# A change to a kernel

A Trainium2 kernel in raw Bass. Each change is traced through the code before it is run; then its result is given, and at the end why.

## The inputs

From the reference program:

~~~python
D_MODEL = 1024
BATCH = 1
SEQ = 256
DEPTH = 2
CHUNK = 64
QBLK = 128
HEAD_DIM = 64
NORM_EPS = 1e-6
A_HEADS = 4
A_QK_WIDTH = A_HEADS * 2 * HEAD_DIM
A_VDIM = 2 * HEAD_DIM
A_WIDTH = A_HEADS * A_VDIM
B_HEADS = 8
B_WIDTH = B_HEADS * HEAD_DIM
C_HEADS = 8
C_KV_HEADS = 2
C_GROUP = C_HEADS // C_KV_HEADS
C_WIDTH = C_HEADS * HEAD_DIM
C_KV_WIDTH = C_KV_HEADS * HEAD_DIM
WINDOW = 128
WIN_CHUNKS = WINDOW // CHUNK
D_HEADS = 8
D_WIDTH = D_HEADS * HEAD_DIM
D_LEFT_CHUNKS = 8
D_BAND = (D_LEFT_CHUNKS + 1) * CHUNK
REL_MAX = 256
REL_SIZE = REL_MAX + CHUNK
EVEN_SPLITS = (A_QK_WIDTH, A_QK_WIDTH, A_WIDTH, A_WIDTH, B_WIDTH, B_WIDTH, B_WIDTH, B_WIDTH, B_HEADS)
ODD_SPLITS = (C_WIDTH, C_KV_WIDTH, C_KV_WIDTH, C_WIDTH, D_WIDTH, D_WIDTH, D_WIDTH, D_WIDTH)
P_EVEN = sum(EVEN_SPLITS)
P_ODD = sum(ODD_SPLITS)
MIX_EVEN = A_WIDTH + B_WIDTH
MIX_ODD = C_WIDTH + D_WIDTH
N_MIXERS = 2
ROPE_THETA = 500000.0
EPS = 1e-6
A_HEADS_2 = 16
A_KV_HEADS = 4
A_HEAD_DIM = 64
B_V = 64
def setup_inputs(seed=0):
    out = dict(first_inputs(seed))
    for name, value in second_inputs(seed + 1).items():
        if name != "x":
            out[name + "_2"] = value
    return out
def setup_inputs(seed=0):
    import zlib
    import numpy as np
    out = dict(_drawn_inputs(seed))
    spreads = {}
    factors = {'a_lambda_k2': 5.091,
     'c_q_norm_g': 2.712,
     'c_sinks': 5.803,
     'd_q_norm_g': 3.039,
     'd_k_norm_g': 3.623,
     'b_q_norm_2': 8.0,
     'b_kv_norm_2': 8.0,
     'final_norm_2': 2.856}
    for name, (base, spread) in spreads.items():
        noise = np.random.default_rng([zlib.crc32(name.encode()), seed]).standard_normal(out[name].shape)
        drawn = base * np.exp(spread * noise) if base else spread * noise
        out[name] = jnp.asarray(drawn.astype(out[name].dtype))
    for name, factor in factors.items():
        out[name] = (out[name] * factor).astype(out[name].dtype)
    return out
~~~

## The kernel

This version passes the check below. Parts that the changes do not touch are left out, as marked.

~~~python
import math
from contextlib import ExitStack
import numpy as np
import concourse.bass as bass
from concourse import mybir
from concourse.alu_op_type import AluOpType as ALU
F32 = mybir.dt.float32
F32R = mybir.dt.float32r
I32 = mybir.dt.int32
ACT = mybir.ActivationFunctionType
AX = mybir.AxisListType
P = 128
SEQ = 256
T = SEQ // P
DM = 1024
KC = DM // P
HD = 64
# ... lines 18 to 21 left out
N_EVEN, N_ODD, N_DSA, N_MLA = 4104, 3328, 2120, 672
Q_LORA, KV_LORA, ROPE = 384, 256, 32
Q_UP, KV_UP = 1536, 2048
FF_BLOCKS = 8
TOPK = 64
BLOCK = 512
# ... lines 28 to 30 left out
R_LAM, R_FB, R_SINK, R_FREQ = 0, 256, 264, 272
ROW_PARAMS = R_FREQ + 24
def weight_units():
    units, first = [], {}
    def columns(stage, matrix, kind, start, end, width, kc=KC, split=1, row=0):
        first.setdefault(stage, len(units))
        for c in range(start, end, width):
            w = min(width, end - c)
            units.append((matrix, kind, row, kc, c, w, [(i * (w // split), w // split) for i in range(split)]))
    for start, end in ((4096, N_EVEN), (0, 512), (512, 1024), (1024, 1536), (2048, 2560), (2560, 3072), (3072, 3584),
                       (1536, 2048), (3584, 4096)):
        columns("even_in", "even_in", "z", start, end, BLOCK)
    columns("even_out", "even_out", "x", 0, DM, BLOCK)
# ... lines 44 to 51 stand in the diff
        for b in range(FF_BLOCKS + 1):
            if b < FF_BLOCKS:
                units.append((f"up{m}", "up", 0, KC, b * BLOCK, BLOCK, [(0, 256), (256, 256)]))
            if b:
                units.append((f"down{m}", "down", 4 * (b - 1), 4, 0, DM, [(0, DM)]))
    mlp(0)
    columns("mla_in_rest", "mla_in", "z", 512, N_MLA, BLOCK)
# ... lines 59 to 64 left out
def program(nc, w, x_in, gain_rows, row_params, positions, rel_band, final_gain, out, upto=99):
    units, first = weight_units()
    mm_after, act_after, dve_after, pair_of = [], [], [], []
    mm = act_n = dve_n = blocks = 0
    block_evacs = []
    for _, kind, _, _, _, _, parts in units:
# ... lines 71 to 84 left out
    def w_view(u):
        matrix, _, row, kc, c, n, _ = units[u]
        return w[matrix][row * P:(row + kc) * P, c:c + n].rearrange("(k p) n -> p k n", p=P)
    ctx = ExitStack()
    with ctx:
        def sb(name, shape, dt=F32):
            return ctx.enter_context(nc.sbuf_tensor(name, shape, dt))
        def sem(name):
            return ctx.enter_context(nc.semaphore(name))
# ... lines 94 to 117 left out
        R_WIDTH = [2, 32, 8, 2, 20, 2, 2, 2, 4, 2, 2, 32, 32]
        ms = [sb(f"ms{i}", [P, n]) for i, n in enumerate(R_WIDTH)]
        rstd = [sb(f"rstd{i}", [P, n]) for i, n in enumerate(R_WIDTH)]
# ... lines 121 to 124 left out
        with both:
            def sa(name, shape, dt=F32):
                return both.enter_context(nc.sbuf_tensor(name, shape, dt))
# ... lines 128 to 141 left out
            wi = sa("wi", [P, T, 8])
# ... lines 143 to 146 left out
        with mlpb:
            def sm(name, shape, dt=F32):
                return mlpb.enter_context(nc.sbuf_tensor(name, shape, dt))
# ... lines 150 to 154 left out
        bank = [ctx.enter_context(nc.psum_tensor(f"bank{i}", [P, BLOCK], F32)) for i in range(8)]
# ... lines 156 to 160 left out
        mm_done, evac_act, evac_dve = sem("mm_done"), sem("evac_act"), sem("evac_dve")
# ... lines 162 to 170 left out
        rstd_ready = [sem(f"rstd_ready{i}") for i in range(13)]
        squares_ready, squares_read = sem("squares_ready"), sem("squares_read")
        act_order, dve_order, pool_order = sem("act_order"), sem("dve_order"), sem("pool_order")
# ... lines 174 to 183 left out
        roped, ki_staged, index_turned, index_ready = sem("roped"), sem("ki_staged"), sem("index_turned"), sem("index_ready")
        logits_done, logits_relu, logits_added = sem("logits_done"), sem("logits_relu"), sem("logits_added")
        mla_roped, kr_staged = sem("mla_roped"), sem("kr_staged")
# ... lines 187 to 191 left out
        for name, (chunks, _, _) in TURNS.items():
            turn_base[name] = n
            n += (chunks + 1) // 2
        X_READY = {"odd": (evac_dve, dve_after[first["even_out"] + 1]), "dsa": (evac_dve, dve_after[first["odd_out"] + 1]),
# ... lines 196 to 200 left out
        z_odd = z[:, 0:T * N_ODD].rearrange("p (t n) -> p t n", t=T)
        z_dsa = z[:, 0:T * N_DSA].rearrange("p (t n) -> p t n", t=T)
        z_mla = tab[:, 0:T * N_MLA].rearrange("p (t n) -> p t n", t=T)
        q_full = z[:, 0:T * Q_UP].rearrange("p (t n) -> p t n", t=T)
# ... lines 205 to 212 left out
        qiT = tab[:, 512:1536].rearrange("p (i q) -> p i q", i=4)
        kiT = tab[:, 1536:1792]
        score = tab[:, 1792:2176]
        rl = tab[:, 2304:3072].rearrange("p (i q) -> p i q", i=2)
# ... lines 217 to 219 left out
        def load_unit(e, u, i=None, per=0):
            matrix, kind, row, kc, c, n, _ = units[u]
# ... lines 222 to 232 left out
            else:
                step = per // 2 if kind == "up" else per
                cols = w[matrix][:, bass.ds(i * (step * n) + c, n)]
                e.dma_start(dst, cols.rearrange("(k p) n -> p k n", p=P)).then_inc(raw_loaded[slot], 16)
        def split_hi(e, u, i=None, per=0):
            if u >= len(units):
                return
            slot, size = u % 2, units[u][3] * units[u][5]
            if i is None:
                e.wait_ge(raw_loaded[slot], 16 * (u // 2 + 1))
                if u >= 2:
                    e.wait_ge(mm_done, mm_after[u - 2])
            else:
                e.wait_ge(raw_loaded[slot], i * (8 * per) + 16 * (u // 2 + 1))
                e.wait_ge(mm_done, i * (mm_after[u - 2 + per] - mm_after[u - 2]) + mm_after[u - 2])
            e.activation(w_hi[slot][:, 0:size], raw[slot][:, 0:size], ACT.Copy).then_inc(hi_split, 1)
        def split_lo_half(e, u, half):
            slot, size = u % 2, units[u][3] * units[u][5] // 2
            cols = slice(half * size, (half + 1) * size)
            e.wait_ge(hi_split, u + 1)
            ins = e.tensor_tensor(w_lo[slot][:, cols], raw[slot][:, cols], w_hi[slot][:, cols].bitcast(F32), ALU.subtract)
            if half:
                ins.then_inc(lo_split, 1)
        def split_lo(e, u, i=None, per=0):
            if u >= len(units):
                return
            slot, size = u % 2, units[u][3] * units[u][5]
            e.wait_ge(hi_split, u + 1 if i is None else i * per + (u + 1))
            e.tensor_tensor(w_lo[slot][:, 0:size], raw[slot][:, 0:size], w_hi[slot][:, 0:size].bitcast(F32),
                            ALU.subtract).then_inc(lo_split, 1)
# ... lines 263 to 276 left out
        def turn_act(e, name):
            chunks, gain, g0 = TURNS[name]
            if X_READY.get(name, (None,))[0] is evac_dve:
                e.wait_ge(mm_done, x_mm_done(name))
            for c in range(chunks):
                if c % 2 == 0:
                    e.wait_ge(turned, turn_base[name] + c // 2 + 1)
                scale = turn_scale(gain, g0 + c)
                ins = e.activation(h_hi[:, c, :], bank[4 + c // 2][:, (c % 2) * SEQ:(c % 2 + 1) * SEQ], ACT.Copy, scale=scale)
                if c % 2 or c == chunks - 1:
                    ins.then_inc(hi_turned, 1)
        def turn_dve(e, name):
            chunks, gain, g0 = TURNS[name]
            for c in range(chunks):
                if c % 2 == 0:
                    e.wait_ge(hi_turned, turn_base[name] + c // 2 + 1)
                scale = turn_scale(gain, g0 + c)
                ins = e.scalar_tensor_tensor(out=h_lo[:, c, :], in0=bank[4 + c // 2][:, (c % 2) * SEQ:(c % 2 + 1) * SEQ],
                                             scalar=scale, in1=h_hi[:, c, :].bitcast(F32), op0=ALU.mult, op1=ALU.subtract)
                if c % 2 or c == chunks - 1:
                    ins.then_inc(lo_turned, 1)
        def wait_turned(e, name):
            e.wait_ge(lo_turned, turn_base[name] + (TURNS[name][0] + 1) // 2)
        def unit_pe(e, u, i=None, per=0, chunk0=0, fresh=None):
            _, kind, _, kc, _, n, parts = units[u]
# ... lines 302 to 305 left out
            for b, (c0, cn) in enumerate(parts):
                j = pair_of[u] + b
                if j >= 2:
                    a, d = block_evacs[j - 2]
                    if i is None:
                        wait_from(e, evac_act, a)
                        wait_from(e, evac_dve, d)
                    else:
                        a1, d1 = block_evacs[j - 2 + per]
                        assert a1 - a in (0, per) and d1 - d == per
                        e.wait_ge(evac_act, i * per + a)
                        e.wait_ge(evac_dve, i * per + d)
                for t in range(T):
                    dst = bank[2 * (j % 2) + t][:, 0:cn]
                    for k in range(kc):
                        if fresh and t == 0 and b == 0:
                            e.wait_ge(lo_turned, turn_base[fresh] + (chunk0 + k) // 2 + 1)
# ... lines 323 to 327 left out
        def unit_eighths_pe(e, u, e0, e1):
            n, j = units[u][5], pair_of[u]
            hi = w_hi[u % 2][:, 0:KC * n].rearrange("p (k n) -> p k n", k=KC)
            lo = w_lo[u % 2][:, 0:KC * n].rearrange("p (k n) -> p k n", k=KC)
            if e0 == 0:
                e.wait_ge(lo_split, u + 1)
                a, d = block_evacs[j - 2]
                wait_from(e, evac_act, a)
                wait_from(e, evac_dve, d)
            for piece in range(e0, e1):
                t = piece // 4
                dst = bank[2 * (j % 2) + t][:, 0:n]
                for k in range(2 * (piece % 4), 2 * (piece % 4) + 2):
                    h, l = h_hi[:, k, t * P:(t + 1) * P], h_lo[:, k, t * P:(t + 1) * P]
                    e.matmul(dst, h, hi[:, k, :], start=(k == 0), stop=False)
                    e.matmul(dst, h, lo[:, k, :], start=False, stop=False)
                    last = e.matmul(dst, l, hi[:, k, :], start=False, stop=(k == KC - 1))
            if e1 == 8:
                last.then_inc(mm_done, 1)
# ... lines 347 to 349 left out
        def unit_z_act(e, u, dst, scale, i=None, per=0):
            for b, (c0, cn) in enumerate(units[u][6]):
                j = pair_of[u] + b
                e.wait_ge(mm_done, mm_value(u, b, i, per))
                c = units[u][4] + c0 if i is None else i * (per * units[u][5]) + (units[u][4] + c0)
                e.activation(dst[:, 0, bass.ds(c, cn)], bank[2 * (j % 2)][:, 0:cn], ACT.Copy, scale=scale).then_inc(evac_act, 1)
        def unit_z_dve(e, u, dst, scale, i=None, per=0):
            for b, (c0, cn) in enumerate(units[u][6]):
                j = pair_of[u] + b
                e.wait_ge(mm_done, mm_value(u, b, i, per))
                c = units[u][4] + c0 if i is None else i * (per * units[u][5]) + (units[u][4] + c0)
                e.tensor_scalar(dst[:, 1, bass.ds(c, cn)], bank[2 * (j % 2) + 1][:, 0:cn], scale, None, ALU.mult).then_inc(evac_dve, 1)
        def unit_x_dve(e, u):
# ... lines 363 to 365 left out
            e.tensor_tensor(x[:, 1, c:c + BLOCK], bank[2 * (j % 2) + 1][:, :], x[:, 1, c:c + BLOCK], ALU.add).then_inc(evac_dve, 1)
        class Order:
            def __init__(self, e, s):
                self.e, self.s, self.n = e, s, 0
            def after(self, ins):
                ins.then_inc(self.s, 1)
                self.n += 1
                self.e.wait_ge(self.s, self.n)
        def x_squares_act(e, r):
            for t in range(T):
                ins = e.activation(mix[:, t, :], x[:, t, :], ACT.Square, scale=DM ** -0.5, accum_out=ms[r][:, t:t + 1])
            ins.then_inc(ms_ready[r], 1)
        def guess_act(e, order, r, count=1):
            n = R_WIDTH[r]
            e.wait_ge(ms_ready[r], count)
            order.after(e.activation(r_log[:, 0:n], ms[r][:, :], ACT.Ln, bias=eps[:, 0:1]))
            e.activation(rstd[r][:, :], r_log[:, 0:n], ACT.Exp, scale=-0.5).then_inc(guess_ready[r], 1)
        def newton_dve(e, order, r, square=None):
            n = R_WIDTH[r]
            y, tmp = rstd[r][:, :], r_tmp[:, 0:n]
            e.wait_ge(guess_ready[r], 1)
            order.after(e.tensor_scalar(ms[r][:, :], ms[r][:, :], EPS, None, ALU.add))
            order.after(e.tensor_tensor(tmp, y, y, ALU.mult))
            order.after(e.tensor_tensor(tmp, tmp, ms[r][:, :], ALU.mult))
            order.after(e.tensor_scalar(tmp, tmp, -0.5, 1.5, ALU.mult, ALU.add))
            if square is None:
                e.tensor_tensor(y, y, tmp, ALU.mult).then_inc(rstd_ready[r], 1)
            else:
                order.after(e.tensor_tensor(y, y, tmp, ALU.mult))
                e.tensor_tensor(square, y, y, ALU.mult).then_inc(rstd_ready[r], 1)
# ... lines 396 to 428 left out
        def qk_evac_mla_act(e, g, p):
# ... lines 430 to 432 left out
            e.activation(qkT[p][0:96, 512:1024], bank[1][0:96, :], ACT.Copy).then_inc(qk_ready, 1)
        def scores_pe(e, g, p, mla=False):
# ... lines 435 to 446 left out
        def row_max_dve(e, g, p, biases, scale=1.0, sink=None):
# ... lines 448 to 459 left out
            if sink is not None:
# ... lines 461 to 465 left out
                e.tensor_tensor(sink_e[p][:, :].rearrange("p (c t) -> p c t", c=2), neg_max[p][:, :].rearrange("p (c t) -> p c t", c=2),
                                sink, ALU.add).then_inc(max_done, 1)
# ... lines 468 to 511 left out
        def inv_sum_dve(e, g, p, sink=False):
            e.wait_ge(probs_done, plus(g, 1))
            wait_from(e, heads_out, plus(g, -1))
            if sink:
                e.tensor_tensor(row_sum[p][:, :], row_sum[p][:, :], sink_e[p][:, :], ALU.add).then_inc(sink_sum, 1)
# ... lines 517 to 571 left out
        SLOTS = {"AB": [(4, 2)] * 4 + [(3, 1)] * 3 + [(4, 0)], "CD": [(3, 1)] * 7 + [(4, 0)]}
        SPLITS = {"AB": {0: 1, 2: 2, 3: 3, 4: 4, 6: 5}, "CD": {0: 1, 2: 2, 4: 3, 6: 4}}
        def slot_pieces(kinds, n, which):
            at = sum(sum(s) for s in SLOTS[kinds][:n]) + (SLOTS[kinds][n][0] if which else 0)
            end, pieces = at + SLOTS[kinds][n][which], []
# ... lines 577 to 589 left out
        def _(sp):
# ... lines 591 to 596 left out
            def stream(u0, count, trips=0, per=2):
                if trips:
                    with sp.Fori(0, trips) as i:
                        for j in range(per):
                            load_unit(sp, u0 + j, i, per)
                else:
                    for j in range(count):
                        load_unit(sp, u0 + j)
            stream(2, first["even_out"] + 2 - 2)
            if upto >= 2:
                stream(first["odd_in"], 2)
                sp.wait_ge(max_done, PAIRS["B"] + 4)
                sp.dma_start(tab[:, 2048:4096], rel_band.rearrange("p h j -> p (h j)")).then_inc(band_loaded, 16)
                stream(first["odd_in"] + 2, 8)
# ... lines 611 to 618 stand in the diff
                u = first[f"mlp{m}"]
                stream(u + 1, 12, trips=3, per=4)
                stream(u + 13, 3)
                if m == 0:
                    stream(u + 16, 1)
                    if upto >= 5:
                        stream(first["mla_in"], first["mlp1"] + 1 - first["mla_in"])
# ... lines 626 to 631 left out
            else:
                sp.wait_ge(*X_READY[{1: "odd", 2: "dsa", 3: "mlp0", 4: "mla", 5: "mlp1"}[upto]])
# ... lines 634 to 637 left out
        def _(pool):
# ... lines 639 to 662 left out
            def stage_static(kinds):
                for kind, i, g in static_pairs(kinds):
                    q, rq, k, rk = static_pair(kind, i)
                    if i == 0:
                        pool.wait_ge(rstd_ready[STATS[kind]], 1)
# ... lines 668 to 670 left out
            def gate_first(v, gate_unit, g0, heads_done, count, gain=None):
                th, gt = v[:, :, 0:512], v[:, :, g0:g0 + 512]
                pool.wait_ge(tanh_first, count)
                pool.wait_ge(evac_dve, dve_after[gate_unit])
                order.after(pool.tensor_scalar(th, th, 1.0, None, ALU.add))
                order.after(pool.tensor_tensor(th, th, gt, ALU.mult))
                if gain is not None:
                    heads = th.rearrange("p t (h d) -> p t h d", h=4)
                    pool.wait_ge(rstd_ready[gain], 1)
# ... lines 680 to 698 left out
            pool.tensor_tensor(bias_d[:, :, :], bias_d[:, :, :], chunked[:, :].unsqueeze(1).to_broadcast([P, 8, SEQ]),
                               ALU.add).then_inc(tables, 1)
# ... lines 701 to 704 left out
            pool.wait_ge(roped, 1)
            pool.wait_ge(qk_turned, PAIRS["S"])
            pool.tensor_copy(staging(ks[0]), z_dsa[:, :, 2048:2112].unsqueeze(2).to_broadcast([P, T, 2, HD])).then_inc(ki_staged, 1)
            pool.wait_ge(index_turned, 1)
            pool.wait_ge(roped, 2)
            def stage_sparse(g, p, i):
                stage_wait_pool(pool, g)
                pool.tensor_copy(staging(qs[p]), heads2(z_dsa, i * HD, 512))
                pool.tensor_copy(staging(ks[p]), heads2(z_dsa, (i >> 2) * HD + 1024, P)).then_inc(staged, 1)
# ... lines 714 to 718 left out
            pool.wait_ge(mla_roped, 1)
            for p in range(2):
                kbuf = ks_mla[p].rearrange("p (c t d) -> p c t d", c=2, t=T)
# ... lines 722 to 727 stand in the diff
                    dst = buf.rearrange("p (c t d) -> p c t d", c=2, t=T)[:, :, :, 0:n]
                    src = full[:, :, bass.ds(i * (2 * step), 2 * step)].rearrange("p t (c s) -> p c t s", c=2)[:, :, :, 0:n]
                    last = pool.tensor_copy(dst, src)
# ... lines 731 to 735 left out
        def _(pe):
            pe.wait_ge(consts, 1)
            pe.wait_ge(rows_loaded, 16)
            pe.transpose(bank[0][:, 0:GAIN_ROWS], mix[0:GAIN_ROWS, 0, 0:P], ident[0:GAIN_ROWS, 0:GAIN_ROWS]).then_inc(gains_turned, 1)
            pe.wait_ge(x_loaded, 16)
            turn_pe(pe, "even", x)
            def project(u0, count, trips=0, chunk0=0, fresh=None):
                if trips:
                    with pe.Fori(0, trips) as i:
                        for j in range(2):
                            unit_pe(pe, u0 + j, i, 2, chunk0)
                else:
                    for j in range(count):
                        unit_pe(pe, u0 + j, chunk0=chunk0, fresh=None if j else fresh)
# ... lines 750 to 818 left out
            unit_pe(pe, first["odd_in"], fresh="odd")
            unit_pe(pe, first["odd_in"] + 1)
            unit_pe(pe, first["odd_in"] + 2)
            static_attention("CD")
            unit_pe(pe, first["odd_out"], fresh="odd_mix")
            unit_pe(pe, first["odd_out"] + 1)
# ... lines 825 to 832 stand in the diff
                    pe.transpose(bank[4 + i // 2][:, (i % 2) * SEQ + t * P:(i % 2) * SEQ + (t + 1) * P],
                                 z_dsa[:, t, 1536 + P * i:1536 + P * (i + 1)], ident[:, :])
            pe.wait_ge(ki_staged, 1)
# ... lines 836 to 849 stand in the diff
                turn(pe, first_pair, 0)
                turn(pe, first_pair + 1, 1)
                scores_pe(pe, first_pair, 0, mla)
                def step(g, p, value_before, scores=True, turns=True):
                    if scores:
                        scores_pe(pe, plus(g, 1), 1 - p, mla)
# ... lines 856 to 874 left out
            def mlp(m):
# ... lines 876 to 896 left out
                def down(v, b, i=None, begins=False, ends=False):
# ... lines 898 to 903 left out
                    for c in range(4):
                        for t in range(T):
                            uh, ul = u_hi[b % 2][:, c, t * P:(t + 1) * P], u_lo[b % 2][:, c, t * P:(t + 1) * P]
                            for half in range(2):
                                dst = bank[4 + 2 * t + half][:, :]
                                cols = slice(half * BLOCK, (half + 1) * BLOCK)
# ... lines 910 to 933 left out
            pe.wait_ge(evac_act, act_after[u - 1])
            pe.wait_ge(evac_dve, dve_after[u - 1])
# ... lines 936 to 948 left out
        def _(act):
# ... lines 950 to 964 left out
            def project(u0, count, dst, scale, trips=0):
                if trips:
                    with act.Fori(0, trips) as i:
                        for j in range(2):
                            split_hi(act, u0 + j + 1, i, 2)
                            unit_z_act(act, u0 + j, dst, scale, i, 2)
                else:
                    for j in range(count):
                        split_hi(act, u0 + j + 1)
                        unit_z_act(act, u0 + j, dst, scale)
# ... lines 975 to 980 stand in the diff
                qk_evac_act(act, pairs[0][2], 0, scales(pairs[0][0]))
                for n, (kind, i, g) in enumerate(pairs):
                    if n in SPLITS[kinds]:
                        split_hi(act, FIRST_FILL[kinds] + SPLITS[kinds][n])
# ... lines 985 to 996 left out
            def squares_act(v, c0, n, unit, at):
                act.wait_ge(evac_act, act_after[unit])
                act.wait_ge(evac_dve, dve_after[unit])
                act.activation(mix[:, :, at:at + n], v[:, :, c0:c0 + n], ACT.Square, scale=HD ** -0.5).then_inc(squares_ready, 1)
            def tanh_act(kinds, half):
# ... lines 1002 to 1004 left out
                act.wait_ge(evac_act, act_after[unit])
                act.wait_ge(evac_dve, dve_after[unit])
# ... lines 1007 to 1029 left out
            act.wait_ge(rstd_ready[0], 1)
# ... lines 1031 to 1038 left out
            guess_act(act, order, 1)
            project(3, 1, z_even, rstd[0][:, 0:1])
            act.wait_ge(gains_ready, 2)
            act.wait_ge(consts, 3)
            static_attention("AB", lambda kind: g_qk[:, "ABCD".index(kind):"ABCD".index(kind) + 1])
            turn_act(act, "even_mix")
# ... lines 1045 to 1056 stand in the diff
            static_attention("CD", lambda kind: g_qk[:, "ABCD".index(kind):"ABCD".index(kind) + 1])
            turn_act(act, "odd_mix")
# ... lines 1059 to 1080 stand in the diff
                evac(first_pair + 1, 1)
                probs_act(act, first_pair, 0, scale)
                def step(g, p, turns=True, probs=True):
                    pt_evac_act(act, g, p)
# ... lines 1085 to 1098 left out
            def mlp(m):
                r, u = (6, 9)[m], first[f"mlp{m}"]
                turn_act(act, f"mlp{m}")
                act.wait_ge(*X_READY[f"mlp{m}"])
                x_squares_act(act, r)
                guess_act(act, order, r)
                def up(v, b, i=None):
                    split_hi(act, v + 1, i, 4)
                    for j in range(2):
                        act.wait_ge(mm_done, mm_value(v, j, i, 4))
                        act.activation(relu[j][:, :], bank[2 * (b % 2) + j][:, :], ACT.Relu).then_inc(relu_done, 1)
# ... lines 1110 to 1119 left out
                with act.Fori(0, 2) as i:
                    up(u + 5, 3, i)
                    split_hi(act, u + 7, i, 4)
                    up(u + 7, 4, i)
                    split_hi(act, u + 9, i, 4)
                up(u + 13, 7)
                split_hi(act, u + 15)
                split_hi(act, u + 16)
# ... lines 1128 to 1142 stand in the diff
                ins = act.activation(mix[:, t, Q_LORA:640], z_mla[:, t, Q_LORA:640], ACT.Square, scale=KV_LORA ** -0.5,
                                     accum_out=ms[8][:, 2 + t:3 + t])
# ... lines 1145 to 1151 stand in the diff
            project_x(first["mla_out"])
            if upto < 6:
                return
            mlp(1)
            act.wait_ge(*X_READY["final"])
            x_squares_act(act, 10)
            guess_act(act, order, 10)
        @block.vector
        def _(dve):
# ... lines 1161 to 1164 left out
            for t in range(T):
                ins = dve.tensor_scalar(angle[:, t, :], rowp[:, R_FREQ:R_FREQ + 24], pos[:, t:t + 1], None, ALU.mult)
# ... lines 1167 to 1180 left out
            dve.tensor_scalar(turns[:, :, :], turns[:, :, :], math.pi / 2, None, ALU.add).then_inc(trig_in, 1)
            for j in range(2):
                ins = dve.tensor_tensor_reduce(r_tmp[:, 0:HD], rowp[:, R_LAM + 128 * j:R_LAM + 128 * j + HD],
# ... lines 1184 to 1187 left out
            ins.then_inc(lam_in, 1)
            dve.wait_ge(gains_turned, 1)
            dve.tensor_copy(gcols[:, :], bank[0][:, 0:GAIN_ROWS]).then_inc(gains_ready, 1)
            dve.wait_ge(gains_ready, 1)
            dve.tensor_scalar(g_mix[:, 0:4], gcols[:, G_SUB:G_SUB + 1].to_broadcast([P, 4]), 0.5 * (1.0 - LAM_INIT), None, ALU.mult)
            for j in range(4):
                ins = dve.tensor_scalar(g_qk[:, j:j + 1], gcols[:, G_HEAD + 2 * j:G_HEAD + 2 * j + 1],
                                        gcols[:, G_HEAD + 2 * j + 1:G_HEAD + 2 * j + 2], HD ** -0.5, ALU.mult, ALU.mult)
            ins.then_inc(gains_ready, 1)
# ... lines 1197 to 1201 left out
            dve.tensor_scalar(lam4[:, 2:4], lam_diff[:, 0:1].to_broadcast([P, 2]), -LAM_INIT, None, ALU.add).then_inc(lam_ready, 1)
            newton_dve(dve, order, 0)
            def project(u0, count, dst, scale, trips=0):
                if trips:
                    with dve.Fori(0, trips) as i:
                        for j in range(2):
                            split_lo(dve, u0 + j + 1, i, 2)
                            unit_z_dve(dve, u0 + j, dst, scale, i, 2)
                else:
                    for j in range(count):
                        split_lo(dve, u0 + j + 1)
                        unit_z_dve(dve, u0 + j, dst, scale)
            def project_x(u0):
# ... lines 1215 to 1220 stand in the diff
                    sink = None
                    if kind == "C":
                        sink = rowp[:, R_SINK + i:R_SINK + i + 5:4].unsqueeze(2).to_broadcast([P, 2, T])
                    row_max_dve(dve, g, g % 2, static_biases(kind, i), sink=sink)
                def difference(i, g):
# ... lines 1226 to 1229 left out
                    for t, cols in ((1, slice(0, 256)), (0, slice(256, 384))):
                        ins = dve.tensor_scalar(sc[p][1][:, cols], sc[p][1][:, cols], inv_sum[p][:, 2 + t:3 + t], None, ALU.mult)
                    order.after(ins)
                    for t, cols in ((1, slice(0, 256)), (0, slice(256, 384))):
                        ins = dve.scalar_tensor_tensor(out=sc[p][0][:, cols], in0=sc[p][0][:, cols], scalar=inv_sum[p][:, t:t + 1],
                                                       in1=sc[p][1][:, cols], op0=ALU.mult, op1=ALU.add)
                    ins.then_inc(diff_done, 1)
# ... lines 1237 to 1286 left out
            def beside_dve(kinds, n, late):
                at = (kinds, n, late)
                if at == ("AB", 2, 0):
                    group_sums(11, 0, mix[:, :, 512:1024], 8, HD, 3).then_inc(squares_read, 1)
                if at == ("AB", 2, 1):
                    group_sums(11, 8, mix[:, :, 512:1024], 8, HD, 4).then_inc(ms_ready[11], 1)
# ... lines 1293 to 1298 left out
                if at == ("CD", 0, 1):
                    group_sums(12, 0, mix[:, :, 512:1024], 8, HD, 7).then_inc(squares_read, 1)
                if at == ("CD", 1, 1):
                    group_sums(12, 8, mix[:, :, 512:1024], 8, HD, 8).then_inc(ms_ready[12], 1)
# ... lines 1303 to 1305 left out
            dve.wait_ge(evac_act, act_after[0])
            dve.wait_ge(evac_dve, dve_after[0])
# ... lines 1308 to 1314 left out
            for s in range(T):
                ins = dve.tensor_scalar(qkT[s][:, :].rearrange("p (h m) -> p h m", h=8),
                                        logf[:, 3, s, :].unsqueeze(2).to_broadcast([P, 8, P]), -1.0, None, ALU.mult)
            ins.then_inc(forget_ready, 1)
# ... lines 1319 to 1321 left out
            dve.tensor_copy(cum[:, :, :], bank[4][:, 0:16].rearrange("p (t h) -> p t h", t=T)).then_inc(cum_ready, 1)
            dve.wait_ge(cum_ready, 1)
            project(2, 1, z_even, rstd[0][:, 1:2])
            group_sums(1, 8, mix[:, :, 512:1024], 8, HD, 2).then_inc(ms_ready[1], 1)
# ... lines 1326 to 1329 left out
            for h in range(8):
# ... lines 1331 to 1333 left out
                ins = dve.scalar_tensor_tensor(out=bias_b[:, h, 256:384], in0=b[:, 0:P], scalar=cum[:, 0, h:h + 1],
                                               in1=causal[:, P:], op0=ALU.add, op1=ALU.add)
            ins.then_inc(bias_ready, 1)
            unit_z_dve(dve, 3, z_even, rstd[0][:, 1:2])
            dve.wait_ge(lam_ready, 1)
            static_attention("AB")
            turn_dve(dve, "even_mix")
# ... lines 1341 to 1350 stand in the diff
            unit_z_dve(dve, first["odd_in"] + 2, z_odd, rstd[3][:, 1:2])
            dve.wait_ge(tables, 9)
            static_attention("CD")
            turn_dve(dve, "odd_mix")
# ... lines 1355 to 1365 stand in the diff
                    heads = v.shape[2]
                    cos = cosine[:, :, f0:f0 + half].unsqueeze(2).to_broadcast([P, T, heads, half])
                    sin = sine[:, :, f0:f0 + half].unsqueeze(2).to_broadcast([P, T, heads, half])
                    a, b = v[:, :, :, 0:half], v[:, :, :, half:2 * half]
                    n = T * heads * half
                    flat = mix[:, :, :].rearrange("p t n -> p (t n)")
                    tmp = [flat[:, at + n * m:at + n * (m + 1)].rearrange("p (t h d) -> p t h d", t=T, h=heads) for m in range(4)]
                    dve.tensor_tensor(tmp[0], a, cos, ALU.mult)
                    dve.tensor_tensor(tmp[1], b, sin, ALU.mult)
                    dve.tensor_tensor(tmp[2], b, cos, ALU.mult)
                    last = dve.tensor_tensor(tmp[3], a, sin, ALU.mult)
                    parts.append((a, b, tmp))
                order.after(last)
                for a, b, tmp in parts:
# ... lines 1380 to 1409 stand in the diff
                for t, cols in halves:
# ... lines 1411 to 1416 stand in the diff
                    if maxima:
                        row_max_dve(dve, plus(g, 1), 1 - p, biases, scale)
                    pt_evac_dve(dve, g, p)
# ... lines 1420 to 1439 left out
            def mlp(m):
# ... lines 1441 to 1469 left out
                dve.wait_ge(rstd_ready[r], 1)
                for t in range(T):
                    for half in range(2):
                        cols = slice(half * BLOCK, (half + 1) * BLOCK)
                        ins = dve.scalar_tensor_tensor(out=x[:, t, cols], in0=bank[4 + 2 * t + half][:, :],
                                                       scalar=rstd_sq[m][:, t:t + 1], in1=x[:, t, cols], op0=ALU.mult, op1=ALU.add)
                ins.then_inc(x_ready, 1)
# ... lines 1477 to 1501 stand in the diff
            if upto < 6:
                return
            mlp(1)
            newton_dve(dve, order, 10)
            dve.wait_ge(rstd_ready[10], 1)
# ... lines 1507 to 1523 left out
        for which in ("q", "k"):
# ... lines 1525 to 1541 left out
~~~

## The check

Each version is built for the chip and then run in the instruction-level simulator with its race detector on. The run must end, and the outputs must be finite and agree with the reference within bounds. A version can fail by a data race, a semaphore race, a deadlock, NaN or inf, wrong values, a read of memory that it has not written, or a refusal by the build. The simulator fills memory that was never written with NaN and refuses most reads of bytes that still belong to an earlier tile. The race detector takes semaphore waits and drains, with what follows from them, as order. Queue order serves between TensorE's matmuls and transposes, except in the row-tile case below; on another engine it does not order a compute instruction's write after an earlier compute instruction's read, whatever the distance. It also counts as data races, when nothing orders them, two engines on one PSUM bank and 32-partition quadrant, reads included; two matmuls from different row tiles of one tiling mode into one bank and quadrant; and two Pool instructions in which different Q7 cores both read or both write the same 16 partitions, the cores being counted from each operand's start partition. A wait on an engine's compute instruction covers its earlier compute instructions. Most reads of SBUF or PSUM bytes last written under another tensor's name are refused, padding included.

## Change 1, to the kernel above

~~~diff
--- before.py
+++ after.py
@@ -44,8 +44,8 @@
     for start, end in ((512, 768), (0, 512), (1280, 1792), (1792, 2304), (2304, 2816), (768, 1280), (2816, 3328)):
         columns("odd_in", "odd_in", "z", start, end, BLOCK)
     columns("odd_out", "odd_out", "x", 0, DM, BLOCK)
-    columns("dsa_in_rest", "dsa_in", "z", 2048, N_DSA, BLOCK)
-    columns("dsa_in", "dsa_in", "z", 0, 2048, BLOCK)
+    for start, end in ((2048, N_DSA), (1536, 2048), (1024, 1536), (0, 512), (512, 1024)):
+        columns("dsa_in", "dsa_in", "z", start, end, BLOCK)
     columns("dsa_out", "dsa_out", "x", 0, DM, BLOCK)
     def mlp(m):
         first[f"mlp{m}"] = len(units)
@@ -611,8 +611,7 @@
             elif upto == 1:
                 stream(first["odd_in"], 1)
             if upto >= 3:
-                stream(first["dsa_in"], 4, trips=2)
-                stream(first["dsa_out"], 3)
+                stream(first["dsa_in"] + 1, 7)
             for m, done in ((0, 4), (1, 6)):
                 if upto < done:
                     break
@@ -722,6 +721,8 @@
                 for c in range(2):
                     ins = pool.tensor_copy(kbuf[:, c, :, HD:96], z_mla[:, :, 640:672])
             ins.then_inc(kr_staged, 1)
+            pool.wait_ge(evac_act, act_after[first["kv_up"]])
+            pool.wait_ge(evac_dve, dve_after[first["kv_up"]])
             def stage_latent(g, p, i):
                 stage_wait_pool(pool, g)
                 for buf, full, step, n in ((qs_mla[p], q_full, 96, 96), (ks_mla[p], kv_full, 128, 64)):
@@ -825,8 +826,10 @@
             if upto < 3:
                 return
             turn_x(pe, "dsa")
-            project(first["dsa_in_rest"], 1, fresh="dsa")
-            project(first["dsa_in"], 4, trips=2)
+            u = first["dsa_in"]
+            project(u, 1, fresh="dsa")
+            project(u + 1, 1)
+            unit_eighths_pe(pe, u + 2, 0, 4)
             pe.wait_ge(roped, 1)
             for i in range(4):
                 for t in range(T):
@@ -836,14 +839,21 @@
             for t in range(T):
                 last = pe.transpose(bank[6][:, t * P:(t + 1) * P], ks[0][:, t * P:(t + 1) * P], ident[:, :])
             last.then_inc(index_turned, 1)
+            unit_eighths_pe(pe, u + 2, 4, 8)
+            def logits(heads):
+                for h in heads:
+                    if h >= 4:
+                        pe.wait_ge(logits_relu, h - 3)
+                    q = qiT[(h % 2) * HD:(h % 2 + 1) * HD, h // 2, :]
+                    k = kiT[(h % 2) * HD:(h % 2 + 1) * HD, :]
+                    pe.matmul(bank[4 + h % 4][:, 0:256], q[:, P:2 * P], k, start=True, stop=True)
+                    pe.matmul(bank[4 + h % 4][:, 256:384], q[:, 0:P], k[:, 0:P], start=True, stop=True).then_inc(logits_done, 1)
             pe.wait_ge(index_ready, 1)
-            for h in range(8):
-                if h >= 4:
-                    pe.wait_ge(logits_relu, h - 3)
-                q = qiT[(h % 2) * HD:(h % 2 + 1) * HD, h // 2, :]
-                k = kiT[(h % 2) * HD:(h % 2 + 1) * HD, :]
-                pe.matmul(bank[h % 4][:, 0:256], q[:, P:2 * P], k, start=True, stop=True)
-                pe.matmul(bank[h % 4][:, 256:384], q[:, 0:P], k[:, 0:P], start=True, stop=True).then_inc(logits_done, 1)
+            logits(range(4))
+            unit_eighths_pe(pe, u + 3, 0, 3)
+            logits(range(4, 8))
+            unit_eighths_pe(pe, u + 3, 3, 8)
+            project(u + 4, 1)
             pe.wait_ge(logits_relu, 8)
             def looped_attention(first_pair, value, mla):
                 turn = turn_qk_mla_pe if mla else turn_qk_pe
@@ -975,6 +985,14 @@
             def project_x(u0):
                 for j in range(2):
                     split_hi(act, u0 + j + 1)
+            def first_unit(name, r, u, dst):
+                turn_act(act, name)
+                split_hi(act, u + 1)
+                act.wait_ge(*X_READY[name])
+                x_squares_act(act, r)
+                guess_act(act, order, r)
+                act.wait_ge(rstd_ready[r], 1)
+                unit_z_act(act, u, dst, rstd[r][:, 0:1])
             def static_attention(kinds, scales):
                 pairs = static_pairs(kinds)
                 dst, r = (z_even, 0) if kinds == "AB" else (z_odd, 3)
@@ -1045,12 +1063,8 @@
             project_x(first["even_out"])
             if upto < 2:
                 return
-            turn_act(act, "odd")
-            act.wait_ge(*X_READY["odd"])
-            x_squares_act(act, 3)
-            guess_act(act, order, 3)
-            act.wait_ge(rstd_ready[3], 1)
-            project(first["odd_in"], 2, z_odd, rstd[3][:, 0:1])
+            first_unit("odd", 3, first["odd_in"], z_odd)
+            project(first["odd_in"] + 1, 1, z_odd, rstd[3][:, 0:1])
             squares_act(z_odd, 0, 640, first["odd_in"] + 1, 0)
             guess_act(act, order, 4)
             project(first["odd_in"] + 2, 1, z_odd, rstd[3][:, 0:1])
@@ -1059,22 +1073,26 @@
             project_x(first["odd_out"])
             if upto < 3:
                 return
-            turn_act(act, "dsa")
-            act.wait_ge(*X_READY["dsa"])
-            x_squares_act(act, 5)
-            guess_act(act, order, 5)
-            act.wait_ge(rstd_ready[5], 1)
-            project(first["dsa_in_rest"], 1, z_dsa, rstd[5][:, 0:1])
-            project(first["dsa_in"], 4, z_dsa, rstd[5][:, 0:1], trips=2)
+            u = first["dsa_in"]
+            first_unit("dsa", 5, u, z_dsa)
+            project(u + 1, 1, z_dsa, rstd[5][:, 0:1])
             act.wait_ge(index_turned, 1)
             act.activation(qiT[:, 0:2, :], bank[4][:, :].rearrange("p (i q) -> p i q", i=2), ACT.Copy)
             act.activation(qiT[:, 2:4, :], bank[5][:, :].rearrange("p (i q) -> p i q", i=2), ACT.Copy)
             act.activation(kiT, bank[6][:, 0:256], ACT.Copy).then_inc(index_ready, 1)
-            for h in range(8):
-                act.wait_ge(logits_done, h + 1)
-                if h >= 2:
-                    act.wait_ge(logits_added, h - 1)
-                act.activation(rl[:, h % 2, :], bank[h % 4][:, 0:384], ACT.Relu).then_inc(logits_relu, 1)
+            def logits(heads):
+                for h in heads:
+                    act.wait_ge(logits_done, h + 1)
+                    if h >= 2:
+                        act.wait_ge(logits_added, h - 1)
+                    act.activation(rl[:, h % 2, :], bank[4 + h % 4][:, 0:384], ACT.Relu).then_inc(logits_relu, 1)
+            split_hi(act, u + 3)
+            unit_z_act(act, u + 2, z_dsa, rstd[5][:, 0:1])
+            logits(range(4))
+            split_hi(act, u + 4)
+            logits(range(4, 8))
+            unit_z_act(act, u + 3, z_dsa, rstd[5][:, 0:1])
+            project(u + 4, 1, z_dsa, rstd[5][:, 0:1])
             def looped_attention(first_pair, mla, scale):
                 evac = (lambda g, p: qk_evac_mla_act(act, g, p)) if mla else (lambda g, p: qk_evac_act(act, g, p, HD ** -0.5))
                 evac(first_pair, 0)
@@ -1128,15 +1146,12 @@
             mlp(0)
             if upto < 5:
                 return
-            turn_act(act, "mla")
-            act.wait_ge(*X_READY["mla"])
-            x_squares_act(act, 7)
-            guess_act(act, order, 7)
-            act.wait_ge(rstd_ready[7], 1)
-            project(first["mla_in_rest"], 2, z_mla, rstd[7][:, 0:1])
+            first_unit("mla", 7, first["mla_in_rest"], z_mla)
+            project(first["mla_in"], 1, z_mla, rstd[7][:, 0:1])
             act.wait_ge(evac_dve, dve_after[first["q_up"] - 1])
             act.wait_ge(evac_act, act_after[first["q_up"] - 1])
             turn_act(act, "latent")
+            split_hi(act, first["q_up"] + 1)
             for t in range(T):
                 act.activation(mix[:, t, 0:Q_LORA], z_mla[:, t, 0:Q_LORA], ACT.Square, scale=Q_LORA ** -0.5,
                                accum_out=ms[8][:, t:t + 1])
@@ -1145,7 +1160,8 @@
             ins.then_inc(ms_ready[8], 1)
             guess_act(act, order, 8)
             act.wait_ge(rstd_ready[8], 1)
-            project(first["q_up"], 2, q_full, rstd[8][:, 0:1])
+            unit_z_act(act, first["q_up"], q_full, rstd[8][:, 0:1])
+            project(first["q_up"] + 1, 1, q_full, rstd[8][:, 0:1])
             project(first["kv_up"], 1, kv_full, rstd[8][:, 2:3])
             looped_attention(PAIRS["L"], True, 96 ** -0.5)
             turn_act(act, "mla_mix")
@@ -1215,6 +1231,12 @@
                 for j in range(2):
                     split_lo(dve, u0 + j + 1)
                     unit_x_dve(dve, u0 + j)
+            def first_unit(name, r, u, dst):
+                turn_dve(dve, name)
+                split_lo(dve, u + 1)
+                newton_dve(dve, order, r)
+                dve.wait_ge(rstd_ready[r], 1)
+                unit_z_dve(dve, u, dst, rstd[r][:, 1:2])
             def static_attention(kinds):
                 pairs = static_pairs(kinds)
                 def maxima(kind, i, g):
@@ -1341,10 +1363,8 @@
             project_x(first["even_out"])
             if upto < 2:
                 return
-            turn_dve(dve, "odd")
-            newton_dve(dve, order, 3)
-            dve.wait_ge(rstd_ready[3], 1)
-            project(first["odd_in"], 2, z_odd, rstd[3][:, 1:2])
+            first_unit("odd", 3, first["odd_in"], z_odd)
+            project(first["odd_in"] + 1, 1, z_odd, rstd[3][:, 1:2])
             group_sums(4, 0, mix[:, :, 0:640], 10, HD, 6).then_inc(ms_ready[4], 1)
             split_lo(dve, first["odd_in"] + 3)
             newton_dve(dve, order, 4)
@@ -1355,11 +1375,9 @@
             project_x(first["odd_out"])
             if upto < 3:
                 return
-            turn_dve(dve, "dsa")
-            newton_dve(dve, order, 5)
-            dve.wait_ge(rstd_ready[5], 1)
-            project(first["dsa_in_rest"], 1, z_dsa, rstd[5][:, 1:2])
-            project(first["dsa_in"], 4, z_dsa, rstd[5][:, 1:2], trips=2)
+            u = first["dsa_in"]
+            first_unit("dsa", 5, u, z_dsa)
+            project(u + 1, 1, z_dsa, rstd[5][:, 1:2])
             def rope(groups):
                 parts = []
                 for v, f0, half, at in groups:
@@ -1380,30 +1398,44 @@
                     dve.tensor_tensor(a, tmp[0], tmp[1], ALU.subtract)
                     last = dve.tensor_tensor(b, tmp[2], tmp[3], ALU.add)
                 return last
-            dve.wait_ge(evac_act, act_after[first["dsa_out"] - 1])
-            dve.wait_ge(evac_dve, dve_after[first["dsa_out"] - 1])
             dve.wait_ge(trig_ready, 1)
+            def evacuated(u):
+                dve.wait_ge(evac_act, act_after[u])
+                dve.wait_ge(evac_dve, dve_after[u])
             def rotated(v, lo, hi, width, at, rot):
                 return v[:, :, lo:hi].rearrange("p t (h d) -> p t h d", d=width)[:, :, :, at:at + rot]
+            evacuated(u + 1)
             rope([(rotated(z_dsa, 1536, 2112, HD, 0, 16), 0, 8, 0)]).then_inc(roped, 1)
             dve.tensor_scalar(wi[:, :, :], z_dsa[:, :, 2112:2120], (8 ** -0.5) * (HD ** -0.5), None, ALU.mult)
-            rope([(rotated(z_dsa, 0, 1280, HD, 0, 16), 0, 8, 576)]).then_inc(roped, 1)
+            split_lo(dve, u + 3)
+            unit_z_dve(dve, u + 2, z_dsa, rstd[5][:, 1:2])
             halves = ((1, slice(0, 256)), (0, slice(256, 384)))
-            for h in range(8):
-                dve.wait_ge(logits_relu, h + 1)
-                for t, cols in halves:
-                    if h == 0:
-                        ins = dve.tensor_scalar(score[:, cols], rl[:, 0, cols], wi[:, t, 0:1], None, ALU.mult)
-                    else:
-                        ins = dve.scalar_tensor_tensor(out=score[:, cols], in0=rl[:, h % 2, cols], scalar=wi[:, t, h:h + 1],
-                                                       in1=score[:, cols], op0=ALU.mult, op1=ALU.add)
-                ins.then_inc(logits_added, 1)
-                dve.wait_ge(logits_added, h + 1)
+            def logits(heads):
+                for h in heads:
+                    dve.wait_ge(logits_relu, h + 1)
+                    for t, cols in halves:
+                        if h == 0:
+                            ins = dve.tensor_scalar(score[:, cols], rl[:, 0, cols], wi[:, t, 0:1], None, ALU.mult)
+                        else:
+                            ins = dve.scalar_tensor_tensor(out=score[:, cols], in0=rl[:, h % 2, cols], scalar=wi[:, t, h:h + 1],
+                                                           in1=score[:, cols], op0=ALU.mult, op1=ALU.add)
+                    ins.then_inc(logits_added, 1)
+                    dve.wait_ge(logits_added, h + 1)
+            logits(range(4))
+            split_lo(dve, u + 4)
+            logits(range(4, 8))
             for t, cols in halves:
                 ins = dve.scalar_tensor_tensor(out=score[:, cols], in0=chunked[:, SEQ - (cols.stop - cols.start):],
                                                scalar=HIDDEN / MASKED, in1=score[:, cols], op0=ALU.mult, op1=ALU.add)
             order.after(ins)
-            for _ in range(TOPK // 8):
+            for taken in range(TOPK // 8):
+                if taken == 2:
+                    evacuated(u + 2)
+                    rope([(rotated(z_dsa, 1024, 1280, HD, 0, 16), 0, 8, 576)])
+                if taken == 5:
+                    unit_z_dve(dve, u + 3, z_dsa, rstd[5][:, 1:2])
+                    evacuated(u + 3)
+                    rope([(rotated(z_dsa, 0, 512, HD, 0, 16), 0, 8, 832)])
                 for t, cols in halves:
                     ins = dve.max(best[:, t, :], score[:, cols])
                 order.after(ins)
@@ -1411,6 +1443,9 @@
                     ins = dve.match_replace(score[:, cols], best[:, t, :], score[:, cols], TAKEN)
                 order.after(ins)
             order.after(dve.tensor_scalar(bias_s, score, (HIDDEN + TAKEN) / 2, MASKED, ALU.is_gt, ALU.mult))
+            project(u + 4, 1, z_dsa, rstd[5][:, 1:2])
+            evacuated(u + 4)
+            rope([(rotated(z_dsa, 512, 1024, HD, 0, 16), 0, 8, 1344)]).then_inc(roped, 1)
             def looped_attention(first_pair, biases, scale, dst):
                 row_max_dve(dve, first_pair, 0, biases, scale)
                 def step(g, p, dst_before, maxima=True):
@@ -1477,25 +1512,24 @@
             mlp(0)
             if upto < 5:
                 return
-            turn_dve(dve, "mla")
-            newton_dve(dve, order, 7)
-            dve.wait_ge(rstd_ready[7], 1)
-            project(first["mla_in_rest"], 2, z_mla, rstd[7][:, 1:2])
+            first_unit("mla", 7, first["mla_in_rest"], z_mla)
+            project(first["mla_in"], 1, z_mla, rstd[7][:, 1:2])
             turn_dve(dve, "latent")
+            u = first["q_up"]
+            split_lo(dve, u + 1)
             newton_dve(dve, order, 8)
             dve.wait_ge(rstd_ready[8], 1)
-            project(first["q_up"], 2, q_full, rstd[8][:, 1:2])
+            evacuated(first["mla_in_rest"])
+            order.after(rope([(rotated(z_mla, 640, 672, 32, 0, 32), 8, 16, 1024)]))
+            unit_z_dve(dve, u, q_full, rstd[8][:, 1:2])
+            q_rope = rotated(q_full, 0, Q_UP, 96, 64, 32)
+            split_lo(dve, u + 2)
+            evacuated(u)
+            rope([(q_rope[:, :, 0:8, :], 8, 16, 0)])
+            unit_z_dve(dve, u + 1, q_full, rstd[8][:, 1:2])
+            evacuated(u + 1)
+            rope([(q_rope[:, :, 8:16, :], 8, 16, 1024)]).then_inc(mla_roped, 1)
             project(first["kv_up"], 1, kv_full, rstd[8][:, 3:4])
-            dve.wait_ge(evac_act, act_after[first["kv_up"]])
-            dve.wait_ge(evac_dve, dve_after[first["kv_up"]])
-            rope([(rotated(z_mla, 640, 672, 32, 0, 32), 8, 16, 0)])
-            dve.wait_ge(dve_order, order.n)
-            q_rope = rotated(q_full, 0, Q_UP, 96, 64, 32)
-            for hh in range(2):
-                last = rope([(q_rope[:, :, 4 * m + 8 * hh:4 * m + 8 * hh + 4, :], 8, 16, 256 + 512 * m) for m in range(2)])
-                if hh == 0:
-                    order.after(last)
-            last.then_inc(mla_roped, 1)
             looped_attention(PAIRS["L"], [(chunked[:, :], chunked[:, P:])] * 2, 96 ** -0.5, latent_out)
             turn_dve(dve, "mla_mix")
             project_x(first["mla_out"])
~~~

### Trace

1. The diff, hunk by hunk.
- Units: `dsa_in` becomes five units, u (2048:2120), u+1 (1536), u+2 (1024), u+3 (0), u+4 (512).
- SP: `stream(first["dsa_in"] + 1, 7)`.
- Pool: waits for the `kv_up` evacuations after `kr_staged`.
- PE: index transposes run inside unit u+2, and logits move to banks 4 to 7, between eighths of u+3.
- ACT: `first_unit` is added; DSA and MLA are reordered.
- DVE: the same, with ropes split into pieces inside the top-k loop and around `q_up`; `wi`, `rl`, `score`, `mix` and `roped` are involved.

2. Does the unit count hold? The old stream loaded four looped units, then `stream(first["dsa_out"], 3)`: seven. The new one loads u+1 to u+4, the two `dsa_out` units and the first MLP unit: seven. `setdefault` keeps `first["dsa_in"]` at the 2048 unit. The splits by ACT run u+1 (`first_unit`), u+2 (`project(u + 1, 1`), u+3, u+4, then u+5 (`project(u + 4, 1`). DVE's `split_lo` calls have the same order. `hi_split` and `lo_split` therefore count without gaps.

3. Can the DSA section deadlock?
- PE runs u, u+1 and half of u+2 (needing `lo_split` u+3, given in `project(u+1)`), then waits `roped` 1. DVE gives that after `evacuated(u + 1)`, which both evacuating engines reach before anything of u+2.
- Pool gives `ki_staged`, PE gives `index_turned`, and ACT gives `index_ready`.
- PE issues heads 0 to 3 with no relu wait, then waits `lo_split` u+4. DVE reaches `split_lo(dve, u + 3)` after the first rope, and its `hi_split` comes from ACT after the index copies.
- Heads 4 to 7 wait `logits_relu` 1 to 4, which ACT gives in `logits(range(4))`; heads 2 and 3 there need `logits_added` 1 and 2, which DVE gives.
- `split_lo(dve, u + 4)` sits after DVE's head 3, and ACT's `split_hi(act, u + 4)` after its head 3.
- PE's `project(u + 4, 1)` needs the evacuation of u+2, already issued on both sides. DVE's late `unit_z_dve(dve, u + 3` at `taken == 5` delays nothing that it waits on itself.

No cycle appears.

4. PSUM banks. Bank 4 holds heads 0 and 4, bank 5 holds 1 and 5, bank 6 holds 2 and 6, bank 7 holds 3 and 7. Heads of one bank have equal parity, hence one row tile, so no two row tiles meet in a bank. Before head 0, ACT's reads of banks 4 to 6 are covered by `index_ready`, and the readers of the x turn by PE's `lo_turned` waits in the `fresh` unit. Head 4 overwrites bank 4 after `pe.wait_ge(logits_relu, h - 3)`, that is 1. The eighths stay in banks 0 to 3, so neither a `start` of a logit nor an evacuation touches the open group. At the end `logits_relu` 8 and, through `roped` 2 and staging, the u+4 evacuations precede attention.

5. Rope scratch in `mix`, 2048 elements. First rope: 9 heads, n = 2*9*8 = 144, elements 0 to 576. Then 4 heads, n = 64, 576 to 832. Then 8 heads, n = 128, 832 to 1344, and 1344 to 1856. The areas are disjoint and inside the tensor. Each rope reads its inputs, runs `order.after(last)`, then writes back. `evacuated` covers both engines' columns, DVE's own included.

6. The line beside the first rope:
`dve.tensor_scalar(wi[:, :, :], z_dsa[:, :, 2112:2120], ...)` carries no increment. Formerly the next statement was the 0:1280 rope, whose `order.after(last)` makes DVE wait on a later DVE instruction and so covers the `wi` write. That rope is gone from here. What orders the write before head 0's `scalar=`-type read `wi[:, t, 0:1]`?
- `split_lo(dve, u + 3)` waits `hi_split`, set by ACT after `index_turned` and the u+1 matmuls. Its own increment of `lo_split` is not waited on by DVE.
- `unit_z_dve(dve, u + 2, ...)` waits `mm_done` for u+2. PE finishes u+2 after `roped` 1 and `lo_split` u+3, both from DVE instructions earlier than `wi`, and `ki_staged`, which Pool gives after `roped` 1.
- `dve.wait_ge(logits_relu, 1)`: ACT's relu 0 follows `logits_done` 1, which follows `index_ready`, which follows `index_turned`, which follows `roped` 1. `roped` was attached to the last rope instruction, issued before `wi`.

7. Could another path carry `wi`? PE's first wait that depends on a DVE instruction after `wi` is `lo_split` u+4 in `unit_eighths_pe(pe, u + 3, 0, 3)`, issued after heads 0 to 3. Relu 0 of ACT has no `logits_added` wait, since that starts at h = 2. `evac_dve` of u+2 is waited on only later. So for head 0, t = 1 and t = 0, the read of `wi` has no semaphore path from its write. From head 1 on, `dve.wait_ge(logits_added, h + 1)` covers it.

8. Does queue order suffice? The Trainium skill's VectorE page says its pipeline flush does not make a same-engine read after write safe, and names a per-partition scalar operand as read stale. It also says one intervening DVE op removed the staleness, and here two stand between: the subtract and the u+2 evacuation. The check, however, takes waits and drains as order and grants queue order to TensorE alone. The printed DVE code waits for its own results in this way elsewhere, as in `dve.wait_ge(gains_ready, 1)` and `dve.wait_ge(lam_ready, 1)`. The pair counts as unordered; the values would probably still be right.

9. MLA. The key rope uses 1024 to 1152 (n = 32) and is followed by `order.after`. The two query halves have n = 256, taking 0 to 1024 and 1024 to 2048. ACT's squares into `mix` end before `rstd_ready[8]`. `evacuated(u)` and `evacuated(u + 1)` precede the two query ropes; with 512-wide units, heads 0 to 7 reach column 768, which crosses into unit u+1 at 512. Is `q_up` 512 wide? 1536 columns with the old call `project(first["q_up"], 2, ...)` mean two units, so 768 each, and heads 0 to 7 end exactly at 768. That suspicion closes.
Pool's staging of `kv_full` now waits for `kv_up` evacuations itself, and `mla_roped` covers the queries.

10. `first_unit`: `split_hi(act, u + 1)` needs `mm_after[u - 1]`, already reached by the previous projection, and does not depend on `rstd`. `split_lo` before `newton_dve` likewise. No harm there.

11. Weighing: counts, banks, scratch and the MLA order hold. The one fault is `wi`, written without a wait before head 0 reads it, on every schedule. The forecast is a data race on `wi` within VectorE; the remaining doubt is whether the detector lets two intervening instructions stand for order.

Verdict before the run: it fails with a data race (chance of passing: 27 in 100).

### Result

The version failed with a data race.

~~~text
RaceCondition: Single-core race (core 0)
READ(wi) without proper synchronization with prior op WRITE(wi) which is DVE instruction #429, but this READ is only synchronized with DVE instructions through #428.
Prior Instruction I-7053 : DVE TensorScalarPtr out=[dt.float32@wi_set:[[16, 128], [1, 16]]] in=[dt.float32@z_set+2112:[[8208, 128], [2120, 2], [1, 8]], 0.04419417382415922] op0=AluOpType.mult reverse0=False op1=AluOpType.bypass reverse1=False apply_transpose=False is_tensor_scalar_addr=False is_scalar_tensor_tensor=False is_tensor_tensor_scan=False negate_second_output=False 
Current Instruction I-7059 : DVE TensorScalarPtr wait:S[logits_relu]>=1 out=[dt.float32@tab_set+1792:[[4096, 128], [1, 256]]] in=[dt.float32@tab_set+2304:[[4096, 128], [1, 256]], dt.float32@wi_set+8:[[16, 128], [1, 1]]] op0=AluOpType.mult reverse0=False op1=AluOpType.bypass reverse1=False apply_transpose=False is_tensor_scalar_addr=False is_scalar_tensor_tensor=False is_tensor_tensor_scan=False negate_second_output=False 
  F
~~~

## Trying a fix

Steps 6 and 7 found this fault: the prior write of `wi` is DVE instruction #429, while head 0's `score` multiply, reading `wi_set+8` under `logits_relu` 1, is ordered only through #428. The repair must make DVE wait for that write; `order.after` does so there.

~~~diff
--- before.py
+++ after.py
@@ -1407,5 +1407,5 @@
             evacuated(u + 1)
             rope([(rotated(z_dsa, 1536, 2112, HD, 0, 16), 0, 8, 0)]).then_inc(roped, 1)
-            dve.tensor_scalar(wi[:, :, :], z_dsa[:, :, 2112:2120], (8 ** -0.5) * (HD ** -0.5), None, ALU.mult)
+            order.after(dve.tensor_scalar(wi[:, :, :], z_dsa[:, :, 2112:2120], (8 ** -0.5) * (HD ** -0.5), None, ALU.mult))
             split_lo(dve, u + 3)
             unit_z_dve(dve, u + 2, z_dsa, rstd[5][:, 1:2])
~~~

The multiply now increments `dve_order` and DVE waits for the new count before `split_lo(dve, u + 3)`, so both halves of head 0 read a finished `wi`. `Order` keeps its own count and the write depends on no later instruction, so neither a count gap nor a deadlock arises. The printed mix areas, banks and MLA ropes look ordered; the remaining risk is a second race in left-out lines that this one hid. Chance of passing: 87 in 100.

The patched version passed the check.

The pass confirms that one wait on the `wi` write closes the race in the simulator, and that no second fault was hidden behind it; the patched version was not run on a chip. The patch cures the fault for the check. It gives up only the freedom of VectorE to go on to `split_lo(dve, u + 3)` before the `wi` write has finished.

## Why change 1 failed

The check decides it: semaphore waits and drains give order, and among compute instructions queue order serves only between TensorE's matmuls and transposes, except in the row-tile case. Before the change the rope over 0:1280 came next, and its `order.after(last)` covered the `wi` write. For the chip, the Trainium skill's VectorE page says one intervening DVE op removes the stale scalar; two stand here.

On a chip. Only the checker objects to this; by the code and the pages no harm to the result on a chip follows (not run).

The trace in hindsight. The forecast was right, and steps 6 and 7 decided it. Step 8's two intervening instructions recount correctly.

Step 3 is false in "before anything of u+2": `project(u + 1, 1` issues `split_hi(act, u + 2)` and `split_lo(dve, u + 2)` before the u+1 evacuations. This closes no cycle.

Step 9's width of 768 rests on left-out lines, inferred from the old call's two units. The pass of the patched version settles, for the simulator, the doubts on deadlock, banks and scratch. The trace named no second fault, and none showed.

To carry over. When a change moves or removes a block that contains a wait on its own engine's counter, list the earlier writes that this wait covered, and find for each first read a wait that follows from an increment at or after the write.
